# A change to a kernel

A Trainium2 kernel in Tile for eight cores. Each change is traced through the code before it is run; then its result is given, and at the end why.

## The inputs

From the reference program:

~~~python
D_MODEL = 2048
BATCH = 1
SEQ = 256
DEPTH = 1
GRID_W = 64
CTX_LEN = 256
RET_HEADS = 4
RET_DK = 256
RET_DV = 256
GLA_HEADS = 4
GLA_DK = 128
GLA_DV = 256
GLA_LOW_RANK = 16
GLA_GATE_NORM = 16.0
CHUNK = 64
D_FF = ((8 * D_MODEL // 3 + 255) // 256) * 256
ROPE_BASE = 10000.0
EPS = 1e-6
RET_QK = RET_HEADS * RET_DK
RET_VW = RET_HEADS * RET_DV
GLA_KW = GLA_HEADS * GLA_DK
GLA_VW = GLA_HEADS * GLA_DV
SPLIT_SIZES = (RET_QK, RET_VW, GLA_KW, GLA_VW, 2 * GLA_LOW_RANK,
               RET_QK, RET_VW, GLA_KW, GLA_VW, D_MODEL, D_MODEL)
N_CTX_COLS = RET_QK + RET_VW + GLA_KW + GLA_VW + 2 * GLA_LOW_RANK
D_IN = sum(SPLIT_SIZES)
kernel_name = 'hybrid_retention_gla_block'
_drawn_inputs = setup_float32
def setup_float32(seed: int = 0) -> dict:
    key = jax.random.key(0)
    ks = jax.random.split(key, 24)
    f32 = jnp.float32
    def nrm(k, shape, scale):
        return jax.random.normal(k, shape, f32) * scale
    ret_init = np.log(-np.log(1.0 - np.exp(np.linspace(np.log(1.0 / 32), np.log(1.0 / 512), RET_HEADS))))
    ret_decay = jnp.asarray(ret_init, f32)[None, None, :] + nrm(ks[10], (DEPTH, 2, RET_HEADS), 0.05)
    return {
        'x': nrm(ks[0], (BATCH, SEQ, D_MODEL), 1.0),
        'c': nrm(ks[1], (BATCH, D_MODEL), 1.0),
        'ctx': nrm(ks[2], (BATCH, CTX_LEN, D_MODEL), 1.0),
        'c_ctx': nrm(ks[3], (D_MODEL,), 1.0),
        'w_mod': nrm(ks[4], (DEPTH, D_MODEL, 6 * D_MODEL), 0.5 * D_MODEL ** -0.5),
        'b_mod': nrm(ks[5], (DEPTH, 6 * D_MODEL), 0.01),
        'norm_mix_pre': 1.0 + nrm(ks[6], (DEPTH, D_MODEL), 0.05),
        'norm_mix_post': 1.0 + nrm(ks[7], (DEPTH, D_MODEL), 0.05),
        'norm_ffn_pre': 1.0 + nrm(ks[8], (DEPTH, D_MODEL), 0.05),
        'norm_ffn_post': 1.0 + nrm(ks[9], (DEPTH, D_MODEL), 0.05),
        'w_in': nrm(ks[11], (DEPTH, D_MODEL, D_IN), D_MODEL ** -0.5),
        'ret_decay': ret_decay,
        'gla_a_up': nrm(ks[12], (DEPTH, 2, GLA_LOW_RANK, GLA_KW), GLA_LOW_RANK ** -0.5),
        'gla_a_bias': nrm(ks[13], (DEPTH, 2, GLA_KW), 0.01),
        'ret_gn': 1.0 + nrm(ks[14], (DEPTH, RET_VW), 0.05),
        'gla_gn': 1.0 + nrm(ks[15], (DEPTH, GLA_VW), 0.05),
        'w_up_ret': nrm(ks[16], (DEPTH, RET_VW, D_MODEL), RET_VW ** -0.5),
        'w_up_gla': nrm(ks[17], (DEPTH, GLA_VW, D_MODEL), GLA_VW ** -0.5),
        'w_out': nrm(ks[18], (DEPTH, D_MODEL, D_MODEL), D_MODEL ** -0.5),
        'ffn_w_gate': nrm(ks[19], (DEPTH, D_MODEL, D_FF), D_MODEL ** -0.5),
        'ffn_w_up': nrm(ks[20], (DEPTH, D_MODEL, D_FF), D_MODEL ** -0.5),
        'ffn_w_down': nrm(ks[21], (DEPTH, D_FF, D_MODEL), D_FF ** -0.5),
    }
def setup_float32(seed=0):
    import zlib
    import numpy as np
    out = dict(_drawn_inputs(seed))
    spreads = {}
    factors = {'b_mod': 3.098,
     'norm_mix_post': 3.506,
     'norm_ffn_pre': 2.85,
     'norm_ffn_post': 3.806,
     'gla_a_bias': 8.0,
     'ret_gn': 5.467,
     'gla_gn': 5.275}
    for name, (base, spread) in spreads.items():
        noise = np.random.default_rng([zlib.crc32(name.encode()), seed]).standard_normal(out[name].shape)
        drawn = base * np.exp(spread * noise) if base else spread * noise
        out[name] = __import__('jax').numpy.asarray(drawn.astype(out[name].dtype))
    for name, factor in factors.items():
        out[name] = (out[name] * factor).astype(out[name].dtype)
    return out
def setup_inputs():
    return {k: jnp.asarray(v).astype(jnp.bfloat16) for k, v in setup_float32(0).items()}
~~~

## The kernel

This version passes the check below. Parts that the changes do not touch are left out, as marked.

~~~python
import math
import numpy as np
import ml_dtypes
from concourse import bass, mybir
BF = mybir.dt.bfloat16
F32 = mybir.dt.float32
ACT = mybir.ActivationFunctionType
ALU = mybir.AluOpType
EPS = 1e-6
GROUPS = [list(range(8))]
AX8 = ("core_a", "core_b", "hbm")
def input_shard_spec():
    return {
        "w_up_ret": (None, None, AX8),
        "w_up_gla": (None, None, AX8),
        "w_out": (None, AX8, None),
        "ffn_w_gate": (None, None, AX8),
        "ffn_w_up": (None, None, AX8),
        "ffn_w_down": (None, AX8, None),
    }
def _consts():
    ident = np.eye(128, dtype=np.float32)
# ... lines 23 to 42 left out
def kernel(tc, ins, outs):
    nc = tc.nc
    PE, V, S, G, SP = nc.tensor, nc.vector, nc.scalar, nc.gpsimd, nc.sync
# ... lines 46 to 60 left out
    ga_off, gb_off = snap(spid * 256 + 7200, 11040), snap(spid * 256 + 9248, 11040)
    w_in = ins["w_in"][0].rearrange("(kt p) n -> p kt n", p=128)
    w_mod = ins["w_mod"][0].rearrange("(kt p) n -> p kt n", p=128)
    x_r = ins["x"][0].rearrange("(a p) d -> p a d", p=128)
    c_r = ins["ctx"][0].rearrange("(a p) d -> p a d", p=128)
    from contextlib import ExitStack
    E = mybir.EngineType
    SYNC = mybir.DependencyInfo(mybir.DependencyClass.Sync, mybir.DependencyReason.DATA)
    with ExitStack() as es:
        W8 = es.enter_context(tc.sbuf_pool(name="w8", bufs=13))
        one = es.enter_context(tc.sbuf_pool(name="one", bufs=1))
        tmp = es.enter_context(tc.sbuf_pool(name="tmp", bufs=2))
        pm = es.enter_context(tc.psum_pool(name="pm", bufs=8))
        es.enter_context(tc.manual_schedule(engines={E.PE, E.Activation, E.DVE, E.Pool, E.SP}))
        def w8(shape, name):
            return W8.tile(shape, BF, name=name, tag="w8")
        def ps(shape, name, dt=F32):
            return pm.tile(shape, dt, name=name, tag="b")
        def T(shape, name, dt=F32):
            return one.tile(shape, dt, name=name)
        flow = []
        def load(out, in_):
            i = SP.dma_start(out=out, in_=in_)
            if len(flow) >= 3:
                tc.add_manual_dep(i.ins, flow[-3].ins.name, SYNC, reason="short load queue")
            flow.append(i)
            return i
        s1 = T([32, 128], "s1", BF)
        S.dma_start(out=s1[0:16, :], in_=ins["c"][0].rearrange("(r p) -> r p", p=128))
        S.dma_start(out=s1[16:32, :], in_=ins["c_ctx"][:].rearrange("(r p) -> r p", p=128))
        cbf = T([128, 1264], "cbf_s", BF)
        S.dma_start(out=cbf[:, 0:128], in_=cbf_d[:, 0:128])
        xx = w8([128, 2, 2048], "xx")
        for a in range(2):
            SP.dma_start(out=xx[:, a, :], in_=x_r[:, a, :])
        ident, wide, ones = cbf[:, 0:128], cbf[:, 128:368], cbf[:, 368:496]
        cosT, nsinT, sinT = cbf[:, 496:752], cbf[:, 752:1008], cbf[:, 1008:1264]
        def load_cols(src, off, name):
            t = w8([128, 16, 256], name)
            for hf in range(2):
                load(t[:, hf * 8:hf * 8 + 8, :], src[:, hf * 8:hf * 8 + 8, bass.ds(off, 256)])
            return t
        wm = []
# ... lines 104 to 113 left out
        G.dma_start(out=bmod[:], in_=ins["b_mod"][0:1, :].rearrange("o (s n) -> o s n", s=6)[:, :, bass.ds(gpid * 256, 256)])
        s2a = T([16, 128], "s2a", BF)
        G.dma_start(out=s2a[:], in_=ins["norm_mix_pre"][0].rearrange("(r p) -> r p", p=128))
        flag = T([128, 4], "flag")
        G.dma_start(out=flag[:], in_=fl_d[bass.ds(gpid, 1), :][0].partition_broadcast(128))
        rdec = T([128, 2], "rdec", BF)
        G.dma_start(out=rdec[:], in_=ins["ret_decay"][0].rearrange("d h -> h d")[bass.ds(gh, 1)][0].partition_broadcast(128))
# ... lines 121 to 133 left out
        with tc.collective(replica_groups=GROUPS, shared_outs=[mod1a[:]], sems=1) as cc:
# ... lines 135 to 146 left out
            pmod = [ps([128, 2, 2], f"pmod{t}") for t in range(2)]
            def mod_mm(s, hf):
                for k in range(hf * 8, hf * 8 + 8):
                    for t in range(2):
                        PE.matmul(pmod[t][:, s, :], lhsT=wm[s][:, k, t * 128:t * 128 + 128], rhs=sc[:, k, :], start=(k == 0), stop=False)
                if hf:
                    for t in range(2):
                        PE.matmul(pmod[t][:, s, :], lhsT=bmod[0:1, s, t * 128:t * 128 + 128], rhs=one2[:], start=False, stop=True)
            xnT = [w8([128, 8, 512], "xnT0"), w8([128, 8, 512], "xnT1")]
            junk = w8([128, 2, 2048], "junk")
            def norm_stat(src, a, on_dve=False):
                ss = tmp.tile([128, 1], F32, name="ss")
                if on_dve:
                    V.tensor_tensor_reduce(out=junk[:, 1, :], in0=src[:, a, :], in1=src[:, a, :], scale=1.0, scalar=0.0,
                                           op0=ALU.mult, op1=ALU.add, accum_out=ss[:])
                else:
                    S.activation(out=junk[:, 0, :], in_=src[:, a, :], func=ACT.Square, accum_out=ss[:])
                V.tensor_scalar(out=ss[:], in0=ss[:], scalar1=1.0 / 2048, scalar2=EPS, op0=ALU.mult, op1=ALU.add)
                G.tensor_tensor(out=ss[:], in0=ss[:], in1=mhalf[:], op=ALU.pow)
                V.tensor_scalar(out=src[:, a, :], in0=src[:, a, :], scalar1=ss[:], scalar2=None, op0=ALU.mult)
            def norm_tr(src, a, tt):
                for hf in range(2):
                    pt = ps([128, 8, 128], "pt", BF)
                    for k in range(8):
                        PE.transpose(pt[:, k, :], src[:, a, (hf * 8 + k) * 128:(hf * 8 + k + 1) * 128], ident)
                    dst = xnT[hf][:, :, tt * 128:tt * 128 + 128]
                    if hf == 0:
                        V.tensor_copy(out=dst, in_=pt[:])
                    else:
                        S.copy(out=dst, in_=pt[:])
            pwarm = ps([128, 128], "pwarm")
            def warm(n):
                for _ in range(n):
                    PE.matmul(pwarm[:], lhsT=ident, rhs=ident, start=True, stop=True)
            warm(30)
            norm_stat(xx, 0)
            th = T([128, 32], "th")
            S.activation(out=th[:], in_=pc[:], func=ACT.Tanh, scale=0.5)
            V.scalar_tensor_tensor(out=th[:], in0=th[:], scalar=1.0, in1=pc[:], op0=ALU.add, op1=ALU.mult)
            V.tensor_scalar(out=sc[:].rearrange("p k c -> p c k"), in0=th[:].rearrange("p (c k) -> p c k", c=2), scalar1=0.5, scalar2=None, op0=ALU.mult)
            norm_stat(xx, 1)
            mod_mm(0, 0)
            norm_tr(xx, 0, 0)
            mod_mm(0, 1)
            norm_tr(xx, 1, 1)
            G.tensor_copy(out=identf[:], in_=ident)
            lg = T([128, 2], "lg")
            S.activation(out=lg[:], in_=rdec[:], func=ACT.Exp)
            mod_mm(1, 0)
            pn = ps([128, 16], "pn", BF)
            PE.transpose(pn[:], s2a[:], ident[0:16, 0:16])
            nwa = T([128, 16], "nwa")
            V.tensor_copy(out=nwa[:], in_=pn[:])
# ... lines 200 to 209 left out
            d1 = tmp.tile([128, 2, 256], F32, name="d1", bufs=1)
            d2 = tmp.tile([128, 2, 256], F32, name="d2", bufs=1)
# ... lines 212 to 217 left out
        def gated(out, in_):
            i = load(out, in_)
            tc.add_manual_dep(i.ins, mod_sent.ins.name, SYNC, reason="behind the exchange")
        cx = w8([128, 2, 2048], "cx")
        gated(wv[:, 8:16, :], w_in[:, 8:16, bass.ds(v_off, 256)])
        wq = w8([128, 16, 256], "wq")
        for a in range(2):
            load(cx[:, a, :], c_r[:, a, :])
            load(wq[:, a * 8:a * 8 + 8, :], w_in[:, a * 8:a * 8 + 8, bass.ds(q_off, 256)])
        SP.dma_start(out=cbf[:, 128:1264], in_=cbf_d[:, 128:1264])
        wg = load_cols(w_in, g_off, "wg")
        s2 = T([52, 128], "s2", BF)
        for i, nm in enumerate(["norm_mix_post", "norm_ffn_pre", "norm_ffn_post"]):
            SP.dma_start(out=s2[i * 16:i * 16 + 16, :], in_=ins[nm][0].rearrange("(r p) -> r p", p=128))
        for i, nm in enumerate(["ret_gn", "gla_gn"]):
            SP.dma_start(out=s2[48 + 2 * i:50 + 2 * i, :], in_=ins[nm][0].rearrange("(h r p) -> h r p", p=128, r=2)[bass.ds(sh, 1)][0])
        wk = load_cols(w_in, k_off, "wk")
        m1v = mod1a[:].rearrange("p r (t s c) -> p s c r t", s=2, t=2)
        amul = T([128, 2, 16], "amul")
        ashf = T([128, 2, 16], "ashf")
        for c in range(2):
            V.scalar_tensor_tensor(out=amul[:, c, :].rearrange("p (r t) -> p r t", t=2), in0=m1v[:, 1, c], scalar=1.0,
                                   in1=nwa[:].rearrange("p (r t) -> p r t", t=2), op0=ALU.add, op1=ALU.mult)
            V.tensor_copy(out=ashf[:, c, :].rearrange("p (r t) -> p r t", t=2), in_=m1v[:, 0, c])
        def modulate(c):
            for k in range(16):
                o = xnT[k // 8][:, k % 8, c * 256:c * 256 + 256]
                if k % 4 == 1:
                    S.activation(out=o, in_=o, func=ACT.Identity, scale=amul[:, c, k:k + 1], bias=ashf[:, c, k:k + 1])
                else:
                    (G if k % 4 == 3 else V).tensor_scalar(out=o, in0=o, scalar1=amul[:, c, k:k + 1], scalar2=ashf[:, c, k:k + 1],
                                                           op0=ALU.mult, op1=ALU.add)
        hx = lambda k: xnT[k // 8][:, k % 8, 0:256]
        hc = lambda k: xnT[k // 8][:, k % 8, 256:512]
        hall = lambda k: xnT[k // 8][:, k % 8, :]
        htok = lambda k, t: xnT[k // 8][:, k % 8, t * 128:t * 128 + 128]
        kfbt = w8([128, 2, 4, 512], "kfb")
        kfb = [kfbt[:, 0], kfbt[:, 1]]
# ... lines 256 to 258 left out
        zu = W8.tile([128, 2, 1024], F32, name="zu", tag="w8")
        zs, us = zu[:, 0], zu[:, 1]
        pvs = {}
        def v_mm(t, k0, k1):
            if k0 == 0:
                pvs[t] = ps([128, 256], f"pv{t}")
            for k in range(k0, k1):
                PE.matmul(pvs[t][:], lhsT=htok(k, t), rhs=wv[:, k, :], start=(k == 0), stop=(k == 15))
        def v_evac(t):
            sm = tmp.tile([128, 1], F32, name="sm")
            S.activation(out=vs[:, t, :], in_=pvs[t][:], func=ACT.Identity, accum_out=sm[:])
            V.tensor_scalar(out=sm[:], in0=sm[:], scalar1=flag[:, 3:4], scalar2=None, op0=ALU.mult)
            V.tensor_scalar(out=vs[:, t, :], in0=vs[:, t, :], scalar1=sm[:], scalar2=None, op0=ALU.add)
        gas = T([128, 4, 32], "gas", BF)
        def ga_low(c):
            pga = ps([128, 2, 32], f"pga{c}")
            for t in range(2):
                for k in range(16):
                    PE.matmul(pga[:, t, :], lhsT=htok(k, 2 * c + t), rhs=wga[:, k, :], start=(k == 0), stop=(k == 15))
            V.tensor_copy(out=gas[:, 2 * c:2 * c + 2, :], in_=pga[:])
        def ga_tr(c):
            pgt = ps([32, 256], f"pgaT{c}", BF)
            for t in range(2):
                PE.transpose(pgt[:, t * 128:t * 128 + 128], gas[:, 2 * c + t, :], ident)
            V.tensor_copy(out=ga[0:32, c * 256:c * 256 + 256], in_=pgt[:])
        def ga_up(c):
            pz = ps([128, 2, 256], f"pz{c}")
            for d in range(2):
                PE.matmul(pz[:, d, :], lhsT=upx[:, d, :], rhs=ga[:, c * 256:c * 256 + 256], start=True, stop=True)
            if c == 0:
                part = lambda ap: ap[:, 256:768].rearrange("p (d t) -> p d t", d=2)
            else:
                part = lambda ap: ap.rearrange("p (d t) -> p d t", d=4)[:, 0:4:3, :]
            S.activation(out=part(us), in_=pz[:], func=ACT.Abs)
            V.tensor_scalar(out=part(zs), in0=pz[:], scalar1=0.0, scalar2=None, op0=ALU.min)
            S.activation(out=part(us), in_=part(us), func=ACT.Exp, scale=-1.0)
        acc_mm = {}
        def proj(nm, w, rhs, n, t, k0, k1):
            if k0 == 0:
                acc_mm[nm, t] = ps([128, n], f"{nm}{t}")
            for k in range(k0, k1):
                PE.matmul(acc_mm[nm, t][:], lhsT=w[:, k, t * 128:t * 128 + 128], rhs=rhs(k), start=(k == 0), stop=(k == 15))
        def rope(src, name, eng):
            a = T([128, 2, 256], name + "a", BF)
            r = T([128, 2, 256], name + "r", BF)
            eng.tensor_tensor(out=a[:], in0=src, in1=cosT.unsqueeze(1).to_broadcast([128, 2, 256]), op=ALU.mult)
            eng.tensor_tensor(out=r[:, 0, :], in0=src[:, 1, :], in1=nsinT, op=ALU.mult)
            eng.tensor_tensor(out=r[:, 1, :], in0=src[:, 0, :], in1=sinT, op=ALU.mult)
            eng.tensor_tensor(out=r[:], in0=r[:], in1=a[:], op=ALU.add)
            return r
        def stat(src, a):
            ss = tmp.tile([128, 1], F32, name="ss")
            S.activation(out=junk[:, 0, :], in_=src[:, a, :], func=ACT.Square, accum_out=ss[:])
            V.tensor_scalar(out=ss[:], in0=ss[:], scalar1=1.0 / 2048, scalar2=EPS, op0=ALU.mult, op1=ALU.add)
            G.tensor_tensor(out=ss[:], in0=ss[:], in1=mhalf[:], op=ALU.pow)
            V.tensor_scalar(out=src[:, a, :], in0=src[:, a, :], scalar1=ss[:], scalar2=None, op0=ALU.mult)
        modulate(0)
        V.tensor_tensor(out=d1[:], in0=d1[:], in1=d2[:], op=ALU.subtract)
        S.activation(out=Dm[:, 2:4, :], in_=dd[:], func=ACT.Exp, scale=lgn[:], bias=lb[:, 1:2])
        dc = tmp.tile([128, 2, 256], F32, name="d2", bufs=1)
        S.activation(out=dc[:], in_=dd[:], func=ACT.Exp, scale=lg[:, 0:1], bias=lb[:, 0:1])
        G.tensor_tensor(out=Dm[:, 2:4, :], in0=Dm[:, 2:4, :], in1=dc[:], op=ALU.add)
        S.activation(out=Dm[:, 0:2, :], in_=d1[:], func=ACT.Exp, bias=flag[:, 2:3])
        for t in range(2):
            v_mm(t, 0, 8)
        for t in range(2):
            v_mm(t, 8, 16)
        v_evac(0)
        v_evac(1)
        ga_low(0)
        stat(cx, 0)
        stat(cx, 1)
        for t in range(2):
            proj("q", wq, hx, 256, t, 0, 8)
        norm_tr(cx, 0, 2)
        ga_tr(0)
        for t in range(2):
            proj("q", wq, hx, 256, t, 8, 16)
        norm_tr(cx, 1, 3)
        modulate(1)
        for t in range(2):
            S.copy(out=qs[:, t, :], in_=acc_mm["q", t][:])
        for t in range(2):
            proj("g", wg, hx, 256, t, 0, 8)
        for d in range(2):
            SP.dma_start(out=upx[16 * d:16 * d + 16, d, :], in_=ins["gla_a_up"][0, d][:, bass.ds(sh * 128, 128)])
        SP.dma_start(out=upx[32:33, :, :], in_=ins["gla_a_bias"][0:1][:, :, bass.ds(sh * 128, 128)])
        blk = T([128, 128], "blk_s")
        SP.dma_start(out=blk[:], in_=blk_d[:])
# ... lines 348 to 377 left out
        for d in range(2):
            qa = tmp.tile([128, 4, 64], F32, name="qa")
# ... lines 380 to 387 left out
        S.copy(out=ks[:, 0, 0:512], in_=acc_mm["k", 0][:])
        V.tensor_copy(out=ks[:, 0, 512:768], in_=acc_mm["k", 0][:, 0:256])
        qg = T([128, 2, 256], "qg", BF)
        for d in range(2):
            exs = []
            for b in range(4):
                ex = tmp.tile([128, 512], BF, name="ex", bufs=5)
# ... lines 395 to 416 left out
        xown = T([128, 2, 256], "xown", BF)
        SP.dma_start(out=xown[:], in_=ins["x"][0][bass.ds(spid * 32, 32), :].rearrange("(t q) (c f) -> (q c) t f", q=16, c=8))
        wup = w8([128, 16, 256], "wup")
        load(wup[:, 0:8, :], ins["w_up_ret"][0].rearrange("(kt p) n -> p kt n", p=128))
        load(wup[:, 8:16, :], ins["w_up_gla"][0].rearrange("(kt p) n -> p kt n", p=128))
        wout = w8([128, 2, 2048], "wout")
        for a in range(2):
            load(wout[:, a, :], ins["w_out"][0, a * 128:a * 128 + 128, :])
        hxh = lambda k, h: xnT[k // 8][:, k % 8, 0:256].rearrange("p (s h q) -> p h s q", h=2, q=16)[:, h]
        sig, pgs = {}, {}
        def gates_mm(h, i):
            if i == 0:
                pgs[h] = ps([128, 4, 128], f"pgt{h}")
            for k in range(16):
                PE.matmul(pgs[h][:, i, :].rearrange("p (s q) -> p s q", q=16), lhsT=wgt[i // 2][:, k, i % 2 * 128:i % 2 * 128 + 128],
                          rhs=hxh(k, h), start=(k == 0), stop=(k == 15))
        def gates_act(h):
            sig[h] = T([128, 4, 128], f"sig{h}", BF)
            S.activation(out=sig[h][:], in_=pgs[h][:], func=ACT.Tanh, scale=0.5)
        def mod_row(dst, s, behind=True):
            for t in range(2):
                for k in range(16):
                    PE.matmul(dst[:, t:t + 1], lhsT=wm2[s][:, k, t * 128:t * 128 + 128], rhs=sc[:, k, 0:1], start=(k == 0), stop=False)
                PE.matmul(dst[:, t:t + 1], lhsT=bmod[0:1, s, t * 128:t * 128 + 128], rhs=one2[:, 0:1], start=False, stop=True)
        def after(i, sent):
            tc.add_manual_dep(i.ins, sent.ins.name, SYNC, reason="behind the exchange")
        def load_wf(groups, c0, n, nm, behind=None):
            lst = []
            for (k0, k1) in groups:
                t = w8([128, k1 - k0, 2 * n], f"wf{nm}{k0}")
                for u, w in enumerate(["ffn_w_gate", "ffn_w_up"]):
                    i = load(t[:, :, u * n:u * n + n], ins[w][0].rearrange("(kt p) n -> p kt n", p=128)[:, k0:k1, c0:c0 + n])
                    if behind is not None:
                        after(i, behind)
                lst.append((t, k0, k1))
            return lst
        wf = lambda lst, k: next(t[:, k - k0, :] for (t, k0, k1) in lst if k0 <= k < k1)
        vec = T([128, 4, 16], "vec", BF)
        vecb = T([128, 4, 2, 16, 8], "vecb", BF)
        v3 = lambda ap: ap.rearrange("p (r t) -> p r t", t=2)
        PTr = T([128, 4, 256], "PTr", BF)
        for hf in range(2):
# ... lines 459 to 478 left out
        mod3a = T([128, 8, 2], "mod3a")
        y1r = w8([128, 2, 2048], "y1r")
        h2a = w8([128, 2, 8, 256], "h2a")
        m2v = mod2a[:].rearrange("p r (s t) -> p s r t", t=2)
        def spread(i):
            V.tensor_copy(out=vecb[:, i].rearrange("p b t c -> p c b t"),
                          in_=vec[:, i, :].rearrange("p (c b) -> p c b", b=2).unsqueeze(3).to_broadcast([128, 8, 2, 16]))
        def rowvec(i, nm):
            p_ = ps([128, 256], nm + "p")
            for b in range(2):
                PE.matmul(p_[:, b * 128:b * 128 + 128], lhsT=vecb[:, i, b].rearrange("p t c -> p (t c)"), rhs=ident, start=True, stop=True)
            r = T([128, 256], nm)
            S.copy(out=r[:], in_=p_[:])
            return r
        sel = lambda c: wide[:, 7 - c:135 - c]
        mT = T([128, 2, 2, 128], "mT", BF)
        oview = oga[:].rearrange("p r (v s h q) -> p r v h s q", v=2, h=2, q=16)
        def up(h, nt):
            pu = ps([128, 2, 128], "pu")
            for u in range(2):
                for k in range(8):
                    PE.matmul(pu[:, u, :].rearrange("p (s q) -> p s q", q=16), lhsT=wup[:, u * 8 + k, nt * 128:nt * 128 + 128],
                              rhs=oview[:, u * 4 + k // 2, k % 2, h], start=(k == 0), stop=(k == 7))
            m = [tmp.tile([128, 128], F32, name=f"m{u}") for u in range(2)]
            for u in range(2):
                V.scalar_tensor_tensor(out=m[u][:], in0=sig[h][:, u * 2 + nt, :], scalar=1.0, in1=pu[:, u, :], op0=ALU.add, op1=ALU.mult)
            V.tensor_tensor(out=mT[:, nt, h, :], in0=m[0][:], in1=m[1][:], op=ALU.add)
        def partial(cc, h, terms, scale, sbt, rct, piece):
            for mc in range(2 * piece, 2 * piece + 2):
                pp = ps([128, 512], "pp")
                for i, (lh, rh) in enumerate(terms):
                    PE.matmul(pp[:], lhsT=lh(h), rhs=rh[:, mc * 512:mc * 512 + 512], start=(i == 0), stop=(i == len(terms) - 1))
                dst = sbt[:, h, mc * 512:mc * 512 + 512]
                if mc % 2 == 0:
                    V.tensor_scalar(out=dst, in0=pp[:], scalar1=scale, scalar2=None, op0=ALU.mult)
                else:
                    S.mul(out=dst, in_=pp[:], mul=scale)
            sl = slice(piece * 1024, piece * 1024 + 1024)
            sem = cc.sems[h * 2 + piece]
            inc = cc.remote_dma_broadcast_einops(rct[:, h, sl], sbt[:, h, sl], remote_sem=sem, rearrange="R (S q) f -> S (R q) f")
            incs[h, piece] = inc
        incs = {}
        def got(cc, h, piece, rct):
            cc.wait_inc(cc.sems[h * 2 + piece], incs[h, piece], acquire=[rct[:, h, piece * 1024:piece * 1024 + 1024]])
        accs = {}
        def reduced(h, rct, c0=0, c1=8):
            if c0 == 0:
                accs[h] = ps([128, 256], "acc")
            for c in range(c0, c1):
                PE.matmul(accs[h][:], lhsT=sel(c), rhs=rct[:, h, c * 256:c * 256 + 256], start=(c == 0), stop=(c == 7))
            return accs[h]
# ... lines 530 to 534 left out
        sq = lambda nm: tmp.tile([128, 256], BF, name=nm, bufs=1)
        for h in range(2):
            S.activation(out=sq("j_")[:], in_=xown[:, h, :], func=ACT.Square, accum_out=sums[:, h, 1:2])
        def norm1_a(h):
            acc, sm = accs[h], sums[:, h, :]
            P1 = T([128, 256], f"P1{h}")
            V.tensor_tensor(out=P1[:], in0=acc[:], in1=G1[:], op=ALU.mult)
            S.activation(out=sq("j_")[:], in_=acc[:], func=ACT.Square, accum_out=sm[:, 0:1])
            V.tensor_tensor_reduce(out=sq("j2")[:], in0=P1[:], in1=P1[:], scale=1.0, scalar=0.0,
                                   op0=ALU.mult, op1=ALU.add, accum_out=sm[:, 3:4])
            V.tensor_tensor_reduce(out=sq("j2")[:], in0=P1[:], in1=xown[:, h, :], scale=2.0, scalar=0.0,
                                   op0=ALU.mult, op1=ALU.add, accum_out=sm[:, 2:3])
            st[h] = P1
        def norm1_b(h, fill=None):
            P1, r = st[h], T([128, 4], f"r{h}")
            p_ = ps([128, 4], f"n1p{h}")
            PE.matmul(p_[:], lhsT=blk[:], rhs=sums[:, h, :], start=True, stop=True)
            V.tensor_scalar(out=r[:, 0:2], in0=p_[:, 0:2], scalar1=EPS, scalar2=None, op0=ALU.add)
            G.tensor_tensor(out=r[:, 0:1], in0=r[:, 0:1], in1=mhalf[:], op=ALU.pow)
            if fill:
                fill()
            V.tensor_copy(out=r[:, 2:3], in_=p_[:, 2:3])
            V.scalar_tensor_tensor(out=r[:, 2:3], in0=p_[:, 3:4], scalar=r[:, 0:1], in1=r[:, 2:3], op0=ALU.mult, op1=ALU.add)
            V.scalar_tensor_tensor(out=r[:, 3:4], in0=r[:, 2:3], scalar=r[:, 0:1], in1=r[:, 1:2], op0=ALU.mult, op1=ALU.add)
            G.tensor_tensor(out=r[:, 3:4], in0=r[:, 3:4], in1=mhalf[:], op=ALU.pow)
            V.scalar_tensor_tensor(out=hs[:, h, :], in0=P1[:], scalar=r[:, 0:1], in1=xown[:, h, :], op0=ALU.mult, op1=ALU.add)
            hn = T([128, 256], f"hn{h}", BF)
            V.scalar_tensor_tensor(out=hn[:], in0=hs[:, h, :], scalar=r[:, 3:4], in1=A2[:], op0=ALU.mult, op1=ALU.mult)
            st[h] = hn
        def norm1_c(cc, h):
            hn = st[h]
            ph = ps([128, 2, 128], "ph")
            for b in range(2):
                PE.matmul(ph[:, b, :], lhsT=ident, rhs=vecb[:, 2, b].rearrange("p t c -> p (t c)"), start=True, stop=False)
                PE.matmul(ph[:, b, :], lhsT=hn[:, b * 128:b * 128 + 128], rhs=ident, start=False, stop=True)
            h2 = T([128, 256], f"h2{h}", BF)
            V.tensor_copy(out=h2[:].rearrange("p (b c q) -> p b c q", b=2, q=16), in_=ph[:].rearrange("p b (q c) -> p b c q", c=8))
            inc = cc.remote_dma_broadcast_einops(h2a[:, h], h2[:], remote_sem=cc.sems[4 + h], repeat="R p f -> S p R f")
            incs[h, 2] = inc
        def got_h2(cc, h):
            cc.wait_inc(cc.sems[4 + h], incs[h, 2], acquire=[h2a[:, h]])
        at = T([128, 6, 2, 128], "at", BF)
        h2v = h2a[:].rearrange("p h r (b c q) -> p h b c r q", b=2, q=16)
        sils = [T([128, 6, 128], f"sil{h}", BF) for h in range(2)]
        def ffn_mm(dst, lst, h, i):
            for k in range(16):
                PE.matmul(dst.rearrange("p (r q) -> p r q", q=16), lhsT=wf(lst, k)[:, i * 128:i * 128 + 128],
                          rhs=h2v[:, h, k % 2, k // 2], start=(k == 0), stop=(k == 15))
        def ffn_a(h, j):
            pf = ps([128, 2, 128], f"pf{j}")
            ffn_mm(pf[:, 0, :], wfA, h, j)
            ffn_mm(pf[:, 1, :], wfA, h, 3 + j)
            S.activation(out=sils[h][:, j, :], in_=pf[:, 0, :], func=ACT.Silu)
            V.tensor_tensor(out=at[:, j, h, :], in0=pf[:, 1, :], in1=sils[h][:, j, :], op=ALU.mult)
        def ffn_b(h, mid=None):
            sil = sils[h]
            pb = [ps([128, 128], f"pb{j}") for j in range(2)]
            for j in range(2):
                ffn_mm(pb[j][:], wfB, h, j)
                S.activation(out=sil[64:128, 3 + j, :], in_=pb[j][0:64, :], func=ACT.Silu)
                S.activation(out=sil[0:64, 4 + j, :], in_=pb[j][64:128, :], func=ACT.Silu)
            pd = [ps([128, 128], f"pd{j}") for j in range(3)]
            ffn_mm(pd[0][:], wfB, h, 2)
            S.activation(out=sil[64:128, 5, :], in_=pd[0][0:64, :], func=ACT.Silu)
            V.tensor_tensor(out=at[0:64, 3, h, :], in0=pd[0][64:128, :], in1=sil[64:128, 3, :], op=ALU.mult)
            if mid:
                mid()
            for j in range(2):
                ffn_mm(pd[1 + j][:], wfB, h, 3 + j)
                V.tensor_tensor(out=at[:, 4 + j, h, :], in0=pd[1 + j][:], in1=sil[:, 4 + j, :], op=ALU.mult)
        with tc.collective(replica_groups=GROUPS, shared_outs=[oga[:], mod2a[:], y1r[:], h2a[:], mod3a[:]], sems=9) as cc:
            PTg = T([128, 4, 256], "PTg", BF)
            S.copy(out=PTg[:, 0, :], in_=pF[:, 0, :])
            V.tensor_copy(out=PTg[:, 1, :], in_=pB[:, 1, :])
            S.copy(out=PTg[:, 2:4, :], in_=pC[:])
            V.copy_predicated(out=PTg[:, 1, 128:256], mask=mask_hi[:], data=pF[:, 1, 128:256])
            V.copy_predicated(out=PTg[:, 0, 0:128], mask=mask_lo[:], data=pB[:, 0, 0:128])
            V.tensor_copy(out=nw[:], in_=pn2[:])
            gn = T([128, 2], "gn")
            V.tensor_tensor(out=gn[:], in0=nw[:, 48:50], in1=nw[:, 50:52], op=ALU.subtract)
            V.scalar_tensor_tensor(out=gn[:], in0=gn[:], scalar=flag[:, 0:1], in1=nw[:, 50:52], op0=ALU.mult, op1=ALU.add)
            V.tensor_scalar(out=gn[:], in0=gn[:], scalar1=0.5, scalar2=None, op0=ALU.mult)
            GG = T([128, 2, 256], "GG", BF)
            for t in range(2):
                pg = acc_mm["g", t]
                tg = tmp.tile([128, 256], F32, name="tg", bufs=1)
                S.activation(out=tg[:], in_=pg[:], func=ACT.Tanh, scale=0.5)
                V.scalar_tensor_tensor(out=tg[:], in0=tg[:], scalar=1.0, in1=pg[:], op0=ALU.add, op1=ALU.mult)
                V.tensor_scalar(out=GG[:, t, :], in0=tg[:], scalar1=gn[:, t:t + 1], scalar2=None, op0=ALU.mult)
            po = ps([128, 2, 256], "po")
            for vt in range(2):
                for i in (4, 5, 6, 7, 2, 3, 1, 0):
                    PT = PTg if i < 4 else PTr
                    PE.matmul(po[:, vt, :], lhsT=vs[:, i % 4, vt * 128:vt * 128 + 128], rhs=PT[:, i % 4, :], start=(i == 4), stop=(i == 0))
            osq = T([128, 2, 256], "osq", BF)
            S.activation(out=osq[:], in_=po[:], func=ACT.Square)
            oG = T([128, 2, 256], "oG")
            V.tensor_tensor(out=oG[:], in0=po[:], in1=GG[:], op=ALU.mult)
            gates_mm(0, 0)
            pss = ps([128, 2], "pss")
            for t in range(2):
                for vt in range(2):
                    PE.matmul(pss[:, t:t + 1], lhsT=osq[:, vt, t * 128:t * 128 + 128], rhs=ones[:, 0:1], start=(vt == 0), stop=(vt == 1))
            r_ = T([128, 2], "orst")
            V.tensor_scalar(out=r_[:], in0=pss[:], scalar1=EPS, scalar2=None, op0=ALU.add)
            G.tensor_tensor(out=r_[:], in0=r_[:], in1=mhalf[:].to_broadcast([128, 2]), op=ALU.pow)
            gates_mm(0, 1)
            prs = ps([128, 256], "prs")
            for t in range(2):
                PE.matmul(prs[:, t * 128:t * 128 + 128], lhsT=r_[:, t:t + 1].to_broadcast([128, 128]), rhs=identf[:], start=True, stop=True)
            og = T([128, 512], "og", BF)
            V.tensor_tensor(out=og[:].rearrange("p (a t) -> p a t", a=2), in0=oG[:],
                            in1=prs[:].unsqueeze(1).to_broadcast([128, 2, 256]), op=ALU.mult)
            inc = cc.remote_dma_broadcast_einops(oga[:], og[:], remote_sem=cc.sems[7], repeat="R p f -> S p R f")
            o_sent = cc.last_trigger
            wfA = load_wf(((0, 6),), 0, 384, "a", o_sent)
            gates_mm(0, 2)
            gates_mm(0, 3)
            gates_act(0)
            pmod2 = ps([128, 3, 2], "pmod2")
            for i, s in enumerate((2, 4, 3)):
                mod_row(pmod2[:, i, :], s)
            mod2 = T([128, 6], "mod2")
            V.tensor_copy(out=mod2[:], in_=pmod2[:].rearrange("p s t -> p (s t)"))
            cc.wait_inc(cc.sems[7], inc, acquire=[oga[:]])
            inc2 = cc.remote_dma_broadcast_einops(mod2a[:], mod2[:], remote_sem=cc.sems[8], repeat="R p f -> S p R f")
            y1s = w8([128, 2, 2048], "y1s")
            wfA += load_wf(((6, 12),), 0, 384, "a", o_sent)
            gates_mm(1, 0)
            for nt in range(2):
                up(0, nt)
            partial(cc, 0, terms1, 0.5, y1s, y1r, 0)
            partial(cc, 0, terms1, 0.5, y1s, y1r, 1)
            gates_mm(1, 1)
            cc.wait_inc(cc.sems[8], inc2, acquire=[mod2a[:]])
            V.tensor_tensor(out=v3(vec[:, 0, :]), in0=m2v[:, 0], in1=v3(nw[:, 0:16]), op=ALU.mult)
            V.scalar_tensor_tensor(out=v3(vec[:, 1, :]), in0=m2v[:, 1], scalar=1.0, in1=v3(nw[:, 16:32]), op0=ALU.add, op1=ALU.mult)
            V.tensor_copy(out=v3(vec[:, 2, :]), in_=m2v[:, 2])
            for i in range(3):
                spread(i)
            gates_mm(1, 2)
            G1 = rowvec(0, "G1")
            got(cc, 0, 0, y1r)
            reduced(0, y1r, 0, 4)
            gates_mm(1, 3)
            gates_act(1)
            got(cc, 0, 1, y1r)
            reduced(0, y1r, 4, 8)
            norm1_a(0)
            wfA += load_wf(((12, 16),), 0, 384, "a")
            wm2[5] = load_cols(w_mod, c256 + 5 * 2048, "wm5")
            wfB = load_wf(((0, 6),), 384, 320, "b")
            up(1, 0)
            A2 = rowvec(1, "A2")
            norm1_b(0, lambda: up(1, 1))
            partial(cc, 1, terms1, 0.5, y1s, y1r, 0)
            norm1_c(cc, 0)
            partial(cc, 1, terms1, 0.5, y1s, y1r, 1)
            got_h2(cc, 0)
            sent = cc.last_trigger
            wfB += load_wf(((6, 11), (11, 16)), 384, 320, "b")
            wd = [w8([128, 2, 2048], f"wd{i}") for i in range(3)]
            for i, (a, b) in enumerate(rows):
                load(wd[i // 2][0:b - a, i % 2, :], ins["ffn_w_down"][0, a:b])
            pmod3 = ps([128, 2], "pmod3")
            mod_row(pmod3, 5)
            mod3 = T([128, 2], "mod3")
            V.tensor_copy(out=mod3[:], in_=pmod3[:])
            got(cc, 1, 0, y1r)
            got(cc, 1, 1, y1r)
            reduced(1, y1r)
            norm1_a(1)
            ffn_a(0, 0)
            norm1_b(1)
            inc3 = cc.remote_dma_broadcast_einops(mod3a[:], mod3[:], remote_sem=cc.sems[6], repeat="R p f -> S p R f")
            ffn_a(0, 1)
            norm1_c(cc, 1)
            ffn_a(0, 2)
            cc.wait_inc(cc.sems[6], inc3, acquire=[mod3a[:]])
            got_h2(cc, 1)
        y2s, y2r = w8([128, 2, 2048], "y2s"), w8([128, 2, 2048], "y2r")
        terms2 = [(lambda h, j=j, n=b - a: at[0:n, j, h, :], wd[j // 2][0:b - a, j % 2, :]) for j, (a, b) in enumerate(rows)]
        fina = w8([128, 2, 8, 256], "fina")
        ov = out[0].rearrange("(r h t) (c f) -> h (t c) r f", r=8, h=2, c=8)
        def norm2_a(h):
            acc = accs[h]
            ss, yo = T([128, 1], f"n2s{h}"), T([128, 256], f"yo{h}")
            S.activation(out=sq("j_")[:], in_=acc[:], func=ACT.Square, accum_out=ss[:])
            V.tensor_tensor(out=yo[:], in0=acc[:], in1=G2[:], op=ALU.mult)
            st[h] = ss, yo
        def norm2_b(cc, h):
            ss, yo = st[h]
            p_ = ps([128, 1], f"n2p{h}")
            PE.matmul(p_[:], lhsT=blk[:], rhs=ss[:], start=True, stop=True)
            V.tensor_scalar(out=ss[:], in0=p_[:], scalar1=EPS, scalar2=None, op0=ALU.add)
            G.tensor_tensor(out=ss[:], in0=ss[:], in1=mhalf[:], op=ALU.pow)
            fin = T([128, 256], f"fin{h}", BF)
            V.scalar_tensor_tensor(out=fin[:], in0=yo[:], scalar=ss[:], in1=hs[:, h, :], op0=ALU.mult, op1=ALU.add)
            incs[h, 3] = cc.remote_dma_broadcast_einops(fina[:, h], fin[:], remote_sem=cc.sems[4 + h], repeat="R p f -> S p R f")
        def store(cc, h):
            cc.wait_inc(cc.sems[4 + h], incs[h, 3], acquire=[fina[:, h]])
            for i, eng in enumerate((SP, S)):
                eng.dma_start(out=ov[h][:, i * 4:i * 4 + 4], in_=fina[:, h, i * 4:i * 4 + 4])
        with tc.collective(replica_groups=GROUPS, shared_outs=[y2r[:], fina[:]], sems=6) as cc:
# ... lines 739 to 741 left out
            for j in range(3):
                ffn_a(1, j)
            G2 = rowvec(3, "G2")
            partial(cc, 0, terms2, 1.0, y2s, y2r, 0)
            partial(cc, 0, terms2, 1.0, y2s, y2r, 1)
            def mid():
                got(cc, 0, 0, y2r)
                got(cc, 0, 1, y2r)
                reduced(0, y2r)
                norm2_a(0)
            ffn_b(1, mid)
            norm2_b(cc, 0)
            partial(cc, 1, terms2, 1.0, y2s, y2r, 0)
            partial(cc, 1, terms2, 1.0, y2s, y2r, 1)
            store(cc, 0)
            got(cc, 1, 0, y2r)
            reduced(1, y2r, 0, 4)
            got(cc, 1, 1, y2r)
            reduced(1, y2r, 4, 8)
            norm2_a(1)
            norm2_b(cc, 1)
            store(cc, 1)
~~~

## The check

Each version is built for the chip and then run in the instruction-level simulator with its race detector on. The run must end, and the outputs must be finite and agree with the reference within bounds. A version can fail by a data race, a semaphore race, a deadlock, NaN or inf, wrong values, a read of memory that it has not written, or a refusal by the build. The simulator fills memory that was never written with NaN and refuses most reads of bytes that still belong to an earlier tile. Tile gives a tile its slot at its first write; tiles of one tag take their slots in the order in which the code first writes them, while other ready work may be reordered; a deadlock over slots is found when the kernel is built. The race detector takes semaphore waits and drains, with what follows from them, as order. Queue order serves between TensorE's matmuls and transposes, except in the row-tile case below; on another engine it does not order a compute instruction's write after an earlier compute instruction's read, whatever the distance. It also counts as data races, when nothing orders them, two engines on one PSUM bank and 32-partition quadrant, reads included; two matmuls from different row tiles of one tiling mode into one bank and quadrant; and two Pool instructions in which different Q7 cores both read or both write the same 16 partitions, the cores being counted from each operand's start partition. A wait on an engine's compute instruction covers its earlier compute instructions. Most reads of SBUF or PSUM bytes last written under another tensor's name are refused, padding included.

## Change 1, to the kernel above

~~~diff
--- before.py
+++ after.py
@@ -78,11 +78,11 @@
             return pm.tile(shape, dt, name=name, tag="b")
         def T(shape, name, dt=F32):
             return one.tile(shape, dt, name=name)
-        flow = []
+        flow, depth = [], [3]
         def load(out, in_):
             i = SP.dma_start(out=out, in_=in_)
-            if len(flow) >= 3:
-                tc.add_manual_dep(i.ins, flow[-3].ins.name, SYNC, reason="short load queue")
+            if len(flow) >= depth[0]:
+                tc.add_manual_dep(i.ins, flow[-depth[0]].ins.name, SYNC, reason="short load queue")
             flow.append(i)
             return i
         s1 = T([32, 128], "s1", BF)
@@ -174,8 +174,8 @@
                         V.tensor_copy(out=dst, in_=pt[:])
                     else:
                         S.copy(out=dst, in_=pt[:])
-            pwarm = ps([128, 128], "pwarm")
             def warm(n):
+                pwarm = ps([128, 128], "pwarm")
                 for _ in range(n):
                     PE.matmul(pwarm[:], lhsT=ident, rhs=ident, start=True, stop=True)
             warm(30)
@@ -239,13 +239,13 @@
             V.scalar_tensor_tensor(out=amul[:, c, :].rearrange("p (r t) -> p r t", t=2), in0=m1v[:, 1, c], scalar=1.0,
                                    in1=nwa[:].rearrange("p (r t) -> p r t", t=2), op0=ALU.add, op1=ALU.mult)
             V.tensor_copy(out=ashf[:, c, :].rearrange("p (r t) -> p r t", t=2), in_=m1v[:, 0, c])
-        def modulate(c):
+        def modulate():
             for k in range(16):
-                o = xnT[k // 8][:, k % 8, c * 256:c * 256 + 256]
+                o = xnT[k // 8][:, k % 8, 0:256]
                 if k % 4 == 1:
-                    S.activation(out=o, in_=o, func=ACT.Identity, scale=amul[:, c, k:k + 1], bias=ashf[:, c, k:k + 1])
+                    S.activation(out=o, in_=o, func=ACT.Identity, scale=amul[:, 0, k:k + 1], bias=ashf[:, 0, k:k + 1])
                 else:
-                    (G if k % 4 == 3 else V).tensor_scalar(out=o, in0=o, scalar1=amul[:, c, k:k + 1], scalar2=ashf[:, c, k:k + 1],
+                    (G if k % 4 == 3 else V).tensor_scalar(out=o, in0=o, scalar1=amul[:, 0, k:k + 1], scalar2=ashf[:, 0, k:k + 1],
                                                            op0=ALU.mult, op1=ALU.add)
         hx = lambda k: xnT[k // 8][:, k % 8, 0:256]
         hc = lambda k: xnT[k // 8][:, k % 8, 256:512]
@@ -306,13 +306,24 @@
             eng.tensor_tensor(out=r[:, 1, :], in0=src[:, 0, :], in1=sinT, op=ALU.mult)
             eng.tensor_tensor(out=r[:], in0=r[:], in1=a[:], op=ALU.add)
             return r
+        def ctx_tr(a):
+            for hf in range(2):
+                pt = ps([128, 8, 128], "pt", BF)
+                for k in range(8):
+                    PE.transpose(pt[:, k, :], cx[:, a, (hf * 8 + k) * 128:(hf * 8 + k + 1) * 128], ident)
+                for k in range(8):
+                    dst, kk = xnT[hf][:, k, 256 + a * 128:384 + a * 128], hf * 8 + k
+                    if hf == 0:
+                        V.tensor_scalar(out=dst, in0=pt[:, k, :], scalar1=amul[:, 1, kk:kk + 1], scalar2=ashf[:, 1, kk:kk + 1], op0=ALU.mult, op1=ALU.add)
+                    else:
+                        S.activation(out=dst, in_=pt[:, k, :], func=ACT.Identity, scale=amul[:, 1, kk:kk + 1], bias=ashf[:, 1, kk:kk + 1])
+        css = [T([128, 1], f"css{a}") for a in range(2)]
         def stat(src, a):
-            ss = tmp.tile([128, 1], F32, name="ss")
-            S.activation(out=junk[:, 0, :], in_=src[:, a, :], func=ACT.Square, accum_out=ss[:])
+            ss = css[a]
             V.tensor_scalar(out=ss[:], in0=ss[:], scalar1=1.0 / 2048, scalar2=EPS, op0=ALU.mult, op1=ALU.add)
             G.tensor_tensor(out=ss[:], in0=ss[:], in1=mhalf[:], op=ALU.pow)
             V.tensor_scalar(out=src[:, a, :], in0=src[:, a, :], scalar1=ss[:], scalar2=None, op0=ALU.mult)
-        modulate(0)
+        modulate()
         V.tensor_tensor(out=d1[:], in0=d1[:], in1=d2[:], op=ALU.subtract)
         S.activation(out=Dm[:, 2:4, :], in_=dd[:], func=ACT.Exp, scale=lgn[:], bias=lb[:, 1:2])
         dc = tmp.tile([128, 2, 256], F32, name="d2", bufs=1)
@@ -323,19 +334,20 @@
             v_mm(t, 0, 8)
         for t in range(2):
             v_mm(t, 8, 16)
+        S.activation(out=junk[:, 0, :], in_=cx[:, 0, :], func=ACT.Square, accum_out=css[0][:])
         v_evac(0)
         v_evac(1)
         ga_low(0)
         stat(cx, 0)
-        stat(cx, 1)
+        S.activation(out=junk[:, 1, :], in_=cx[:, 1, :], func=ACT.Square, accum_out=css[1][:])
         for t in range(2):
             proj("q", wq, hx, 256, t, 0, 8)
-        norm_tr(cx, 0, 2)
+        ctx_tr(0)
+        stat(cx, 1)
         ga_tr(0)
         for t in range(2):
             proj("q", wq, hx, 256, t, 8, 16)
-        norm_tr(cx, 1, 3)
-        modulate(1)
+        ctx_tr(1)
         for t in range(2):
             S.copy(out=qs[:, t, :], in_=acc_mm["q", t][:])
         for t in range(2):
@@ -433,7 +445,7 @@
         def gates_act(h):
             sig[h] = T([128, 4, 128], f"sig{h}", BF)
             S.activation(out=sig[h][:], in_=pgs[h][:], func=ACT.Tanh, scale=0.5)
-        def mod_row(dst, s, behind=True):
+        def mod_row(dst, s):
             for t in range(2):
                 for k in range(16):
                     PE.matmul(dst[:, t:t + 1], lhsT=wm2[s][:, k, t * 128:t * 128 + 128], rhs=sc[:, k, 0:1], start=(k == 0), stop=False)
@@ -493,16 +505,22 @@
         sel = lambda c: wide[:, 7 - c:135 - c]
         mT = T([128, 2, 2, 128], "mT", BF)
         oview = oga[:].rearrange("p r (v s h q) -> p r v h s q", v=2, h=2, q=16)
-        def up(h, nt):
-            pu = ps([128, 2, 128], "pu")
+        pus = {}
+        def up_mm(h, nt):
+            pu = pus[h, nt] = ps([128, 2, 128], "pu")
             for u in range(2):
                 for k in range(8):
                     PE.matmul(pu[:, u, :].rearrange("p (s q) -> p s q", q=16), lhsT=wup[:, u * 8 + k, nt * 128:nt * 128 + 128],
                               rhs=oview[:, u * 4 + k // 2, k % 2, h], start=(k == 0), stop=(k == 7))
+        def up_ev(h, nt):
+            pu = pus[h, nt]
             m = [tmp.tile([128, 128], F32, name=f"m{u}") for u in range(2)]
             for u in range(2):
                 V.scalar_tensor_tensor(out=m[u][:], in0=sig[h][:, u * 2 + nt, :], scalar=1.0, in1=pu[:, u, :], op0=ALU.add, op1=ALU.mult)
             V.tensor_tensor(out=mT[:, nt, h, :], in0=m[0][:], in1=m[1][:], op=ALU.add)
+        def up(h, nt):
+            up_mm(h, nt)
+            up_ev(h, nt)
         def partial(cc, h, terms, scale, sbt, rct, piece):
             for mc in range(2 * piece, 2 * piece + 2):
                 pp = ps([128, 512], "pp")
@@ -602,6 +620,7 @@
             for j in range(2):
                 ffn_mm(pd[1 + j][:], wfB, h, 3 + j)
                 V.tensor_tensor(out=at[:, 4 + j, h, :], in0=pd[1 + j][:], in1=sil[:, 4 + j, :], op=ALU.mult)
+        wfA = load_wf(((0, 6),), 0, 384, "a")
         with tc.collective(replica_groups=GROUPS, shared_outs=[oga[:], mod2a[:], y1r[:], h2a[:], mod3a[:]], sems=9) as cc:
             PTg = T([128, 4, 256], "PTg", BF)
             S.copy(out=PTg[:, 0, :], in_=pF[:, 0, :])
@@ -639,6 +658,8 @@
             V.tensor_scalar(out=r_[:], in0=pss[:], scalar1=EPS, scalar2=None, op0=ALU.add)
             G.tensor_tensor(out=r_[:], in0=r_[:], in1=mhalf[:].to_broadcast([128, 2]), op=ALU.pow)
             gates_mm(0, 1)
+            pmod2 = ps([128, 3, 2], "pmod2")
+            mod_row(pmod2[:, 0, :], 2)
             prs = ps([128, 256], "prs")
             for t in range(2):
                 PE.matmul(prs[:, t * 128:t * 128 + 128], lhsT=r_[:, t:t + 1].to_broadcast([128, 128]), rhs=identf[:], start=True, stop=True)
@@ -647,24 +668,23 @@
                             in1=prs[:].unsqueeze(1).to_broadcast([128, 2, 256]), op=ALU.mult)
             inc = cc.remote_dma_broadcast_einops(oga[:], og[:], remote_sem=cc.sems[7], repeat="R p f -> S p R f")
             o_sent = cc.last_trigger
-            wfA = load_wf(((0, 6),), 0, 384, "a", o_sent)
+            depth[0] = 2
             gates_mm(0, 2)
+            mod_row(pmod2[:, 1, :], 4)
             gates_mm(0, 3)
             gates_act(0)
-            pmod2 = ps([128, 3, 2], "pmod2")
-            for i, s in enumerate((2, 4, 3)):
-                mod_row(pmod2[:, i, :], s)
+            mod_row(pmod2[:, 2, :], 3)
             mod2 = T([128, 6], "mod2")
             V.tensor_copy(out=mod2[:], in_=pmod2[:].rearrange("p s t -> p (s t)"))
             cc.wait_inc(cc.sems[7], inc, acquire=[oga[:]])
             inc2 = cc.remote_dma_broadcast_einops(mod2a[:], mod2[:], remote_sem=cc.sems[8], repeat="R p f -> S p R f")
             y1s = w8([128, 2, 2048], "y1s")
             wfA += load_wf(((6, 12),), 0, 384, "a", o_sent)
-            gates_mm(1, 0)
             for nt in range(2):
                 up(0, nt)
             partial(cc, 0, terms1, 0.5, y1s, y1r, 0)
             partial(cc, 0, terms1, 0.5, y1s, y1r, 1)
+            gates_mm(1, 0)
             gates_mm(1, 1)
             cc.wait_inc(cc.sems[8], inc2, acquire=[mod2a[:]])
             V.tensor_tensor(out=v3(vec[:, 0, :]), in0=m2v[:, 0], in1=v3(nw[:, 0:16]), op=ALU.mult)
@@ -684,34 +704,37 @@
             wfA += load_wf(((12, 16),), 0, 384, "a")
             wm2[5] = load_cols(w_mod, c256 + 5 * 2048, "wm5")
             wfB = load_wf(((0, 6),), 384, 320, "b")
-            up(1, 0)
+            up_mm(1, 0)
             A2 = rowvec(1, "A2")
-            norm1_b(0, lambda: up(1, 1))
+            up_mm(1, 1)
+            norm1_b(0, lambda: up_ev(1, 0))
+            up_ev(1, 1)
+            norm1_c(cc, 0)
             partial(cc, 1, terms1, 0.5, y1s, y1r, 0)
-            norm1_c(cc, 0)
             partial(cc, 1, terms1, 0.5, y1s, y1r, 1)
+            warm(16)
             got_h2(cc, 0)
             sent = cc.last_trigger
             wfB += load_wf(((6, 11), (11, 16)), 384, 320, "b")
             wd = [w8([128, 2, 2048], f"wd{i}") for i in range(3)]
             for i, (a, b) in enumerate(rows):
                 load(wd[i // 2][0:b - a, i % 2, :], ins["ffn_w_down"][0, a:b])
+            ffn_a(0, 0)
+            got(cc, 1, 0, y1r)
+            got(cc, 1, 1, y1r)
+            reduced(1, y1r)
+            norm1_a(1)
+            ffn_a(0, 1)
+            norm1_b(1)
+            ffn_a(0, 2)
+            norm1_c(cc, 1)
             pmod3 = ps([128, 2], "pmod3")
             mod_row(pmod3, 5)
             mod3 = T([128, 2], "mod3")
             V.tensor_copy(out=mod3[:], in_=pmod3[:])
-            got(cc, 1, 0, y1r)
-            got(cc, 1, 1, y1r)
-            reduced(1, y1r)
-            norm1_a(1)
-            ffn_a(0, 0)
-            norm1_b(1)
             inc3 = cc.remote_dma_broadcast_einops(mod3a[:], mod3[:], remote_sem=cc.sems[6], repeat="R p f -> S p R f")
-            ffn_a(0, 1)
-            norm1_c(cc, 1)
-            ffn_a(0, 2)
+            got_h2(cc, 1)
             cc.wait_inc(cc.sems[6], inc3, acquire=[mod3a[:]])
-            got_h2(cc, 1)
         y2s, y2r = w8([128, 2, 2048], "y2s"), w8([128, 2, 2048], "y2r")
         terms2 = [(lambda h, j=j, n=b - a: at[0:n, j, h, :], wd[j // 2][0:b - a, j % 2, :]) for j, (a, b) in enumerate(rows)]
         fina = w8([128, 2, 8, 256], "fina")
@@ -756,6 +779,7 @@
             store(cc, 0)
             got(cc, 1, 0, y2r)
             reduced(1, y2r, 0, 4)
+            warm(20)
             got(cc, 1, 1, y2r)
             reduced(1, y2r, 4, 8)
             norm2_a(1)
~~~

### Trace

1. Hunks, in order.
- `flow, depth`: the queue distance becomes a mutable number, 3 at first.
- `warm`: a new `pwarm` PSUM tile (tag `b`) per call.
- `modulate`: columns 0:256 of `xnT` only, scalars at index 0.
- `ctx_tr`, `css`: context transposes evacuated with scale and shift; two new [128,1] tiles; `stat` loses its Square.
- The Squares move out; `junk[:, 1]` is used; `norm_tr(cx)` and `modulate(1)` go.
- `mod_row` loses an unused argument.
- `up` is split, with a `pus` dict.
- The first `wfA` load moves ahead of the second collective and loses its `o_sent` edge.
- `pmod2` and its rows are interleaved with the gates; `depth[0] = 2`; `gates_mm(1, 0)` moves later.
- `norm1_c(cc, 0)` comes before `partial(1, piece 0)`; `warm(16)` is added; `mod_row(5)` and `inc3` move to the end; the two last waits swap.
- `warm(20)` sits between the halves of `reduced(1)`.

2. Can the depth change close a cycle? Each load waits on `flow[-depth[0]]`, an earlier load. The load just after the switch waits on the load two before it. Every edge points backwards on SP, and the list is far longer than 2, so no cycle and no bad index.

3. Does per-call `pwarm` read or disturb anything? It is written by `PE.matmul(pwarm[:], lhsT=ident, rhs=ident, start=True, stop=True)` and read by nobody. `ident` is `cbf[:, 0:128]`, loaded at the start in a `one` tile. For `warm(20)`, `accs[1]` is open with c=0..3 summed. The Trainium skill's PSUM page says `first_mm` clears bits over the bank written only, and each `ps` tile is padded to one bank. So the sums in `accs[1]` survive and c=4..7 add to them.

4. Context path: who writes what before each read?
- `css[0]` is written by the Square with `accum_out=css[0][:]`, then read by `stat(cx, 0)`. `css[1]` likewise precedes `stat(cx, 1)`.
- `ctx_tr(0)` comes after `stat(cx, 0)` and reads `cx[:, 0]`. `ctx_tr(1)` comes after `stat(cx, 1)`.
- a=0, hf=0, k=0: dst is `xnT[0][:, 0, 256:384]`, kk=0. a=0, hf=1, k=3: `xnT[1][:, 3, 256:384]`, kk=11. a=1, hf=1, k=7: `xnT[1][:, 7, 384:512]`, kk=15. All 16×256 context columns are covered.
- The old code gave `x*amul[:,1,k]+ashf[:,1,k]` after a bf16 copy; the new one gives the same from PSUM. Both `c` rows of `amul` and `ashf` are filled by the loop before.
Values agree.

5. Are the operands legal? VectorE reads bf16 from PSUM as its single tensor input; the pointer scalars are fp32 in SBUF and share a dtype. ScalarE reads bf16 PSUM with pointer scale and bias. Reads of any dtype at element alignment are allowed. Each `pt` has one evacuating engine (V for hf=0, S for hf=1), and the PE writes are ordered by Tile's dependencies, so no two engines meet in a bank.

6. Could `modulate()` collide with `ctx_tr` on `xnT`? Columns 0:256 against 256:512 are disjoint. `junk[:, 1]` had no printed writer other than the unused `on_dve` arm, and nothing reads it.

7. The Square of `cx[:, 0]` now stands ahead of `v_evac` on ScalarE. Does the `cx` load depend on `v_evac`? The load is earlier on SP, and `cx` is first written before `wq` and the others. `pv0` and `pv1` stay held a little longer: pv0, pv1, pga0 make 3 banks, then q0, q1, two `pt`, and `pgaT0` give 8. No circle arises, since Square needs only the load.

8. PSUM at the second collective. Before `po`, the tiles `pF`, `pB`, `pC`, `pn2`, g0, g1 are held at most; `po` and `pgs[0]` fill 8. Then `pss`, `pmod2`, `prs` need three releases. The `PTg` copies free `pF`, `pB` and `pC`, and `nw` frees `pn2`, on V and S ahead of anything that needs `pss`. The pool turns over.

9. Are the `pmod2` groups safe when split? Rows 2, 4, 3 go to `pmod2[:, 0..2, :]`. Each `t` column closes with `stop=True` before the next `start`. The gates matmuls between are in another bank. `start` on a later column clears bits but not finished data. `wm2[2]`, `[4]`, `[3]` were used here before too and no visible load sits between, so their loads come earlier in left-out lines.

10. `up` split. `up_mm(1, 0)`, `A2p`, `up_mm(1, 1)`, `n1p0`, `ph` hold 5 banks plus `pp`. `up_ev(1, 0)` runs as the fill and `up_ev(1, 1)` after `norm1_b(0)`; both read `sig[1]`, written by `gates_act(1)` earlier. `mT[:, :, 1, :]` is complete before `partial(cc, 1, ...)`. `m0` and `m1` rotate over two buffers with V alone using them.

11. The moved `wfA` load: can the w8 slots (13) lock? The tile is [128, 6, 768] bf16, 9216 bytes, and is now first written before the shared outputs. Held when the collective opens: `xnT` ×2, `wgt` ×2, `wm2` ×3, `wup`, `wout` = 9; `y1r`, `h2a` = 11; `wfA` 0 = 12; `oga`, if it is in w8, 13. It fits if `vs` or another late-read tile is not in w8; those declarations are left out. If such a tile were there, a shared output could wait at entry for a release inside the block. No printed line shows one.

12. Later slots. `y1s`, `wfA` 6 and `wfA` 12 take the three `wm2` slots. `wm5` and three `wfB` take `xnT` ×2 and `wgt` ×2 after `gates_mm(1, 3)`. `wd` ×3 takes `oga`, `wup`, `wout`. `gates_mm(1, 0)` after the partials only delays releases; the `wfA` 12 load comes later and needs a `wm2` slot. For the last collective `y2s`, `y2r`, `fina` take `y1s`, `y1r`, `wm5`; `mod_row(pmod3, 5)` is still before the block ends.

13. Semaphores. h2 uses sems 4 and 5, mod3 sem 6, partials 0 to 3; each is met by one broadcast's `inc`. The new order has every send before its own wait: `norm1_c(cc, 1)` before `got_h2(cc, 1)`, `inc3` before its wait. All cores run the same order, so no core waits on an unsent broadcast. `sent` still follows `partial(1, 1)`. `mod3a` is still acquired before the block ends.

14. Dropping `o_sent` from the first load removes no data edge, since `wfA` is filled from an input and read by `ffn_mm` under Tile's tracking. `wfA += ...` extends a list defined before the block.

15. Weighing: no printed line gives a fault. The riskiest new access is the early `wfA` write into w8; the count of 13 closes it on the visible tiles, with a slot deadlock as the residue. The forecast is a pass.

Verdict before the run: it passes the check (chance of passing: 77 in 100).

### Result

The version passed the check.

## Why change 1 passed

A near version deadlocked:

~~~text
concourse.bass_interp.DeadlockException: Deadlock detected!
 Core 4 deadlocked waiting for Sem124 (DMAHOSTGEN0_88), sem=48 is_ge 64 in instruction I-3957
 Core 4 deadlocked waiting for Sem107 (collective_6_88), sem=16 is_ge 32 in instruction I-3920
~~~

From that version to this one:

~~~diff
--- before.py
+++ after.py
@@ -736,5 +736,4 @@
             got_h2(cc, 1)
             cc.wait_inc(cc.sems[6], inc3, acquire=[mod3a[:]])
-            got_h2(cc, 1)
         y2s, y2r = w8([128, 2, 2048], "y2s"), w8([128, 2, 2048], "y2r")
         terms2 = [(lambda h, j=j, n=b - a: at[0:n, j, h, :], wd[j // 2][0:b - a, j % 2, :]) for j, (a, b) in enumerate(rows)]
~~~

The change moves the closing waits of the second collective, and the near version leaves the old `got_h2(cc, 1)` behind. The passing version has one after `norm1_c(cc, 1)`, which makes one broadcast into `h2a[:, 1]` and stores its count in `incs[1, 2]`.

The near version differs only by a second `got_h2(cc, 1)` after `cc.wait_inc(cc.sems[6], inc3, acquire=[mod3a[:]])`. The rule, a settled fact of the tools, is that `wait_inc`, as called here, only declares that a semaphore will gain a count; it sends nothing. Two declarations of `incs[1, 2]` on `cc.sems[5]` promise 16 + 16 = 32, while the pushes bring 8 senders × 2 = 16. That matches `sem=16 is_ge 32` on `collective_6_88`, likely `cc.sems[5]`; the message does not name the slot.

The declaration runs nothing itself. The wait falls, among others, on later readers of `h2a[:, 1]`, here `ffn_mm` through `ffn_a(1, j)`; the message does not tie I-3920 to a line. The other wait, `sem=48 is_ge 64`, is likely a dependent of the stalled work; the message does not tie it to a line.

The simulator found this while running, not the build, so the same program would likely hang on a chip (not run).

The trace in hindsight. Step 13 decided it: it sets each semaphore against "one broadcast's `inc`", which is the count the near version broke, 32 announced against 16 sent. Recounted: step 8's 6 + 2 banks, step 10's 5 banks, step 11's 9, 11, 12 and 13 slots and 9216 bytes, and step 12's three and four slots add up as the trace lists them. Steps 7, 8, 9, 11 and 12 rested partly on left-out lines, such as where `vs`, `oga` and the `pF` group are made and where `wm2` is loaded. The pass settles step 11's doubt: the early `wfA` tile causes no slot deadlock.

To carry over. When a change moves a `wait_inc` or a helper that wraps one, count the declarations on each semaphore against the broadcasts sent to it, because a leftover declaration promises increments that nobody sends.
